# A change to a kernel

A Trainium2 kernel in Tile for eight cores. Each change is traced through the code before it is run; then its result is given, and at the end why.

## The inputs

From the reference program:

~~~python
D_MODEL = 1024
BATCH = 1
SEQ = 1024
DEPTH = 1
CHUNK = 64
A_HEADS = 8
A_KV_HEADS = 2
A_HEAD_DIM = 64
A_GROUP = A_HEADS // A_KV_HEADS
A_WINDOW = 128
A_WIN_CHUNKS = A_WINDOW // CHUNK
A_KEYS = A_WIN_CHUNKS * CHUNK
B_HEADS = 4
B_HEAD_DIM = 128
CONV_WIDTH = 4
PEER_HEADS = 8
N_KEYS = 128
N_EXPERTS = N_KEYS * N_KEYS
PEER_QUERY_DIM = 256
PEER_TOPK = 16
PEER_TOKEN_BLOCK = 128
LN_EPS = 1e-5
NORM_EPS = 1e-6
DN_ALPHA = (2 * DEPTH) ** 0.25
DN_BETA = (8 * DEPTH) ** -0.25
A_Q_W = A_HEADS * A_HEAD_DIM
A_KV_W = A_KV_HEADS * A_HEAD_DIM
B_W = B_HEADS * B_HEAD_DIM
MIX_WIDTH = A_Q_W + B_W
IN_WIDTHS = (A_Q_W, A_KV_W, A_KV_W, 3 * B_W, B_W, B_HEADS, B_HEADS)
IN_PROJ_W = sum(IN_WIDTHS)
IN_SPLITS = tuple(int(s) for s in np.cumsum(IN_WIDTHS)[:-1])
kernel_name = 'hybrid_swa_gdn_peer_deepnorm'
~~~

The reference program's inputs, by name, type and shape, before any split over the cores:

~~~text
x: bfloat16 [1, 1024, 1024]
ln_in_g: bfloat16 [1024]
ln_in_b: bfloat16 [1024]
w_in: bfloat16 [1, 1024, 2824]
conv_w: bfloat16 [1, 4, 1536]
a_sinks: bfloat16 [1, 8]
b_a_log: bfloat16 [1, 4]
b_dt_bias: bfloat16 [1, 4]
b_norm_w: bfloat16 [1, 128]
w_out: bfloat16 [1, 1024, 1024]
ln1_g: bfloat16 [1, 1024]
ln1_b: bfloat16 [1, 1024]
w_query: bfloat16 [1, 1024, 2048]
sub_keys: bfloat16 [1, 8, 2, 128, 128]
expert_u: bfloat16 [1, 16384, 1024]
expert_v: bfloat16 [1, 16384, 1024]
ln2_g: bfloat16 [1, 1024]
ln2_b: bfloat16 [1, 1024]
~~~

## The kernel

This version passes the check below. Parts that the changes do not touch are left out, as marked.

~~~python
import numpy as np
import ml_dtypes
import concourse.bass as bass
import concourse.tile as tile
from concourse import mybir
BF = mybir.dt.bfloat16
F16 = mybir.dt.float16
F32 = mybir.dt.float32
I32 = mybir.dt.int32
ACT = mybir.ActivationFunctionType
OP = mybir.AluOpType
AX = mybir.AxisListType
GROUPS = [list(range(8))]
ALPHA = 2.0 ** 0.25
LN_EPS = 1e-5
NORM_EPS = 1e-6
# ... lines 17 to 22 left out
def _tables():
# ... lines 24 to 30 left out
    bias = [np.where(vis, -(2.0 ** -(h + 1)) * dist, -30000.0) for h in range(8)]
# ... lines 32 to 47 left out
    cb = np.concatenate(cols, axis=1).astype(np.float16)
# ... lines 49 to 55 left out
    for k, v in fparts.items():
        foff[k] = o
        o += v.shape[1]
        fcols.append(v)
    cf = np.concatenate(fcols, axis=1).astype(np.float32)
    ci = np.ascontiguousarray(np.broadcast_to(np.arange(128, dtype=np.int32)[None, :], (128, 128)))
    flag = np.ones((8, 128, 1), np.float32)
    flag[0] = 0.0
    mrow = np.zeros((8, 192), np.float32)
    mrow[0, :64] = -30000.0
    idt = np.eye(128).astype(np.float16)
    idb = np.concatenate([np.eye(128), np.broadcast_to(np.repeat(np.arange(128), 2)[None, :], (128, 256))], axis=1).astype(ml_dtypes.bfloat16)
    return idt, idb, cb, off, cf, foff, ci, flag, mrow.astype(np.float16)
def kernel(tc, ins, outs):
    nc = tc.nc
    V, S, G, T, D = nc.vector, nc.scalar, nc.gpsimd, nc.tensor, nc.sync
    idt_np, idb_np, cb_np, off, cf_np, foff, ci_np, flag_np, mrow_np = _tables()
    idt_d = nc.inline_tensor(idt_np, name="tab_idt")
    idb_d = nc.inline_tensor(idb_np, name="tab_idb")
    cb_d = nc.inline_tensor(cb_np, name="tab_cb")
# ... lines 76 to 81 left out
    w_out = ins["w_out"][0]
    wq = ins["w_query"][0]
    sk = ins["sub_keys"][0]
    eu = ins["expert_u"][0]
    ev = ins["expert_v"][0]
    pid = nc.partition_id()
    halo0 = ((pid + 7) & 7) * 128 + 64
    keep = tc.alloc_tile_pool(name="keep", bufs=1)
    ps = tc.alloc_tile_pool(name="ps", bufs=6, space=bass.MemoryType.PSUM)
    def pst(name, dt=F32, tag="p", n=512):
# ... lines 92 to 98 stand in the diff
    hT1 = keep.tile([128, 8, 128], F16, name="hT1")
    sel4 = keep.tile([128, 896], F16, name="sel4")
    idt = sel4[:, 384:512]
    idb = keep.tile([128, 384], BF, name="idb")
    identb = idb[:, 0:128]
    iota2 = idb[:, 128:384]
    mhalf = keep.tile([128, 16], F32, name="mhalf")
    one1 = keep.tile([128, 1], F32, name="one1")
    g2b = keep.tile([128, 2, 1024], BF, name="g2b")
    skT = keep.tile([128, 16, 128], BF, name="skT")
    cf = keep.tile([128, cf_np.shape[1]], F32, name="cf")
    ci = keep.tile([128, 128], I32, name="ci")
    colv = keep.tile([128, 80], F32, name="colv")
# ... lines 112 to 118 stand in the diff
    xh = wa.tile([64, 1024], BF, name="xh")
    vecs = wa.tile([128, 128], BF, name="vecs")
    G.memset(vecs[:], 0.0)
    D.dma_start(out=idb[:], in_=idb_d[:, :])
    D.dma_start(out=xo[:], in_=x[bass.ds(pid * 128, 128), :])
    D.dma_start(out=xh[:], in_=x[bass.ds(halo0, 64), :])
    for n, k in enumerate(("ln_in_g", "ln_in_b")):
        D.dma_start(out=vecs[8 * n:8 * n + 8, :], in_=ins[k][:].rearrange("(k p) -> k p", p=128))
    for n, k in enumerate(("ln1_g", "ln1_b")):
        D.dma_start(out=vecs[16 + 8 * n:24 + 8 * n, :], in_=ins[k][0].rearrange("(k p) -> k p", p=128))
    D.dma_start(out=vecs[32:80, :], in_=ins["conv_w"][0].rearrange("t (b p) -> (t b) p", p=128))
    D.dma_start(out=sel4[:, 384:512], in_=idt_d[:, :])
    flag = w1.tile([128, 1], F32, name="flag")
    mrow = w1.tile([1, 192], F16, name="mrow")
# ... lines 133 to 159 stand in the diff
        return cf[:, foff[k] + a:foff[k] + a + n]
    def b4(ap, n=4):
        return ap.unsqueeze(1).to_broadcast([128, n, 128])
    def rsq(out, in_, eps, scale=1.0):
        n, m = out.shape[0], out.shape[1]
        V.tensor_scalar(out, in_, scale, eps, OP.mult, OP.add)
        G.tensor_tensor(out, out, mhalf[0:n, 0:m], OP.pow)
    def stats(srcs, n, nm, pool, eps):
        st = pool.tile([n, 2, 6], F32, name="st" + nm)
        mv = pool.tile([n, 2], F32, name="mv" + nm)
        rs = pool.tile([n, 1], F32, name="rs" + nm)
        nb = pool.tile([n, 1], F32, name="nb" + nm)
        for i in range(2):
            V.bn_stats(st[:, i, :], srcs[i])
        V.bn_aggr(mv[:], fl(st[:]))
        rsq(rs[:], mv[:, 1:2], eps)
        V.scalar_tensor_tensor(nb[:], mv[:, 0:1], -1.0, rs[:], OP.mult, OP.mult)
        return mv, rs, nb
    S.preload_act_table_set("natural_log_exp_and_others")
    mvo, rso, nbo = stats([xo[:, 0:512], xo[:, 512:1024]], 128, "o", w1, LN_EPS)
    mvh, rsh, nbh = stats([xh[:, 0:512], xh[:, 512:1024]], 64, "h", w1, LN_EPS)
    xno = wa.tile([128, 1024], F16, name="xno")
    xnh = wa.tile([64, 1024], F16, name="xnh")
    V.tensor_scalar(xno[:], xo[:], mvo[:, 0:1], rso[:], OP.subtract, OP.mult)
    S.activation(xnh[:], xh[:], ACT.Identity, bias=nbh[:], scale=rsh[:])
# ... lines 185 to 209 stand in the diff
        for b in blks:
# ... lines 211 to 253 stand in the diff
        pcv = pst("pcv")
        for b in range(4):
            s = 4 * g + b
            for tp in range(4):
                T.matmul(pcv[:, 128 * b:128 * (b + 1)], xc[:, s, tp:tp + 128], dg[:, BLK[s], tp, :], start=tp == 0, stop=tp == 3)
# ... lines 259 to 279 stand in the diff
    fac = w1.tile([128, 24], F32, name="fac")
    def l2(o):
        V.tensor_tensor(sq[:, o:o + 4, :], qkv[:, o:o + 4, :], qkv[:, o:o + 4, :], OP.mult)
        V.tensor_reduce(ssq[:, o:o + 4], sq[:, o:o + 4, :], AX.X, OP.add)
        rsq(rq[:, o:o + 4], ssq[:, o:o + 4], NORM_EPS)
    qk = w1.tile([128, 4, 4, 128], F16, name="qk", tag="t4")
    wk = w1.tile([128, 4, 2, 128], F16, name="wk")
    kd = w1.tile([128, 4, 128], F16, name="kd")
    qkT = w1.tile([128, 4, 4, 128], F16, name="qkT")
    def scl(dst, o, f):
        V.tensor_tensor(dst, qkv[:, o:o + 4, :], f.unsqueeze(2).to_broadcast([128, 4, 128]), OP.mult)
    def tr4(n, eng):
        pt = pst("pt", F16)
        for h in range(4):
# ... lines 294 to 301 stand in the diff
    tr4(2, V.tensor_copy)
    scl(qk[:, 3, :, :], 4, fac[:, 12:16])
# ... lines 304 to 312 stand in the diff
        for k in range(8):
            T.matmul(pq[:, 128 * j:128 * (j + 1)], wat[:, k, 128 * j:128 * (j + 1)], hT[:, k, 64:192], start=k == 0, stop=k == 7)
    S.activation(fl(qa[:]), pq[:], ACT.Copy, scale=0.125)
    mT = w1.tile([128, 4, 128], F16, name="mT")
    inT = w1.tile([128, 4, 128], F16, name="inT")
    cnT = w1.tile([128, LEVELS, 4, 128], F16, name="cnT", tag="t8")
    dT = w1.tile([128, 4, 128], F16, name="dTl")
    dn = w1.tile([128, 4, 128], F16, name="dnl")
    pkk = pst("pkk")
    for h in range(4):
        T.matmul(pkk[:, 128 * h:128 * (h + 1)], qkT[:, 2, h, :], qkT[:, 3, h, :], start=True, stop=True)
    V.tensor_tensor(mT[:], pkk[:].rearrange("p (a b) -> p a b", a=4), decT[:], OP.mult)
    for l in range(3):
        V.tensor_tensor(cnT[:, l, :, :], mT[:], b4(C("lv", 128 * l)), OP.mult)
        if l == 0:
            V.tensor_tensor(dT[:], cnT[:, 0, :, :], b4(idt), OP.add)
    for l in range(3, LEVELS):
        G.tensor_tensor(cnT[:, l, :, :], mT[:], b4(C("lv", 128 * l)), OP.mult)
    pt = pst("ptd", F16)
    for h in range(4):
        T.transpose(pt[:, 128 * h:128 * (h + 1)], dT[:, h, :], idt)
    S.copy(fl(dn[:]), pt[:, 0:512])
    wa.release()
    wm = tc.alloc_tile_pool(name="wm", bufs=1, reuse_waits="tile")
    ka = wm.tile([128, 192], F16, name="ka")
    kk = wm.tile([128, 2, 192], F16, name="kk")
    va0 = wm.tile([128, 128], F16, name="va0")
    va1 = wm.tile([64, 128], F16, name="va1")
    nws = wm.tile([128, 128], F16, name="nws")
    zw = wm.tile([128, 4, 128], F16, name="zw")
    prh = []
    mx = wm.tile([128, 8], F32, name="mx")
    nmx = wm.tile([128, 8], F32, name="nmx")
    esk = wm.tile([128, 8], F32, name="esk")
    den = wm.tile([128, 8], F32, name="den")
    prT = wm.tile([128, 8, 128], F16, name="prT")
    prT2 = wm.tile([64, 8, 128], F16, name="prT2")
    yt = wm.tile([128, 1024], F16, name="yt")
    yT = wm.tile([128, 8, 128], F16, name="yT")
    bia = C("bias", 0, 1536).rearrange("p (h e) -> p h e", h=8)
    def f_ka():
# ... lines 354 to 357 left out
    def f_kk():
# ... lines 359 to 362 left out
    def f_va():
# ... lines 364 to 367 left out
    def f_vb():
# ... lines 369 to 372 left out
    def f_q0():
# ... lines 374 to 376 left out
    def f_q1():
        scl(qk[:, 0, :, :], 0, fac[:, 0:4])
        tr4(0, S.copy)
    def f_q2():
        scl(qk[:, 1, :, :], 0, fac[:, 4:8])
        tr4(1, S.copy)
    def f_in():
# ... lines 384 to 388 left out
    def f_v():
        for h in range(4):
            S.activation(wk[:, h, 0, :], qkv[:, 8 + h, :], ACT.Copy, scale=beta[:, h:h + 1])
    def f_kbe():
        for h in range(4):
            S.activation(wk[:, h, 1, :], qkv[:, 4 + h, :], ACT.Copy, scale=fac[:, 16 + h:17 + h])
    def f_kd():
        for h in range(4):
            G.tensor_scalar(kd[:, h, :], qkv[:, 4 + h, :], fac[:, 20 + h:21 + h], None, OP.mult)
    def f_zw():
        V.tensor_scalar(nws[:], nw[:], 1.0 / ALPHA, None, OP.mult)
        V.tensor_tensor(zw[:], zs[:].rearrange("p (h d) -> p h d", h=4), b4(nws[:]), OP.mult)
    def f_att(g2):
        def f():
            if g2 == 0:
                prh.append(w1.tile([128, 8, 192], F16, name="pr", tag="t4"))
            pr = prh[0]
            p_ = pst("psc", tag="q")
            h0 = 4 * (g2 // 2) + g2 % 2
            for u in range(2):
                h = h0 + 2 * u
                r = slice(64 * (h % 2), 64 * (h % 2) + 64)
                o_ = p_[:, 192 * u:192 * (u + 1)]
                T.matmul(o_, idt, bia[:, h, :], start=True, stop=False)
                T.matmul(o_, C("ones")[0:1, :], mrow[:], start=False, stop=False)
                T.matmul(o_, qa[r, h // 2, :], kk[r, h // 4, :], start=False, stop=True)
            hs = slice(h0, h0 + 3, 2)
            V.tensor_reduce(mx[:, hs], p_[:, 0:384].rearrange("p (u e) -> p u e", u=2), AX.X, OP.max)
            V.tensor_tensor(mx[:, hs], mx[:, hs], small[:, hs], OP.max)
            V.tensor_scalar(nmx[:, hs], mx[:, hs], -1.0, None, OP.mult)
            V.tensor_tensor(esk[:, hs], small[:, hs], nmx[:, hs], OP.add)
            for u in range(2):
                h = h0 + 2 * u
                S.activation(pr[:, h, :], p_[:, 192 * u:192 * u + 192], ACT.Exp, bias=nmx[:, h:h + 1], accum_out=den[:, h:h + 1])
        return f
    def f_den():
        S.activation(esk[:], esk[:], ACT.Exp)
        V.tensor_tensor(den[:], den[:], esk[:], OP.add)
        V.tensor_scalar(den[:], den[:], ALPHA, None, OP.mult)
        V.reciprocal(den[:], den[:])
    def f_prT(n):
        def f():
            pt = pst("ptp", F16)
            if n == 0:
                for h in range(8):
                    T.transpose(pt[:, 128 * h:128 * (h + 1)], prh[0][:, h, 0:128], idt)
                V.tensor_copy(fl(prT[:]), pt[:])
            else:
                for h in range(8):
                    T.transpose(pt[0:64, 128 * h:128 * (h + 1)], prh[0][:, h, 128:192], idt)
                S.copy(fl(prT2[:]), pt[0:64, :])
        return f
    def f_pv():
# ... lines 442 to 446 left out
        V.tensor_tensor(yt[:, 0:512].rearrange("p (h d) -> p h d", h=8), pya[:].rearrange("p (h d) -> p h d", h=8),
                        den[:].unsqueeze(2).to_broadcast([128, 8, 64]), OP.mult)
    def f_yT():
        pt = pst("pyT", F16)
        for k in range(4):
            T.transpose(pt[:, 128 * k:128 * (k + 1)], yt[:, 128 * k:128 * (k + 1)], idt)
        S.copy(fl(yT[:, 0:4, :]), pt[:, 0:512])
    def f_sk(m):
        def f():
            pt = pst("psk", BF)
            for n in range(8):
                T.transpose(pt[:, 128 * n:128 * (n + 1)], skn[:, 8 * m + n, :], identb)
            (S.copy if m else V.tensor_copy)(fl(skT[:, 8 * m:8 * m + 8, :]), pt[:])
# ... lines 460 to 474 stand in the diff
            f()
        done[0] += n
    wqs = keep.tile([128, 8, 2048], BF, name="wqs", tag="b1")
    for k in range(8):
        D.dma_start(out=wqs[:, k, :], in_=wq[128 * k:128 * (k + 1), :])
    cp = (V.tensor_copy, S.copy)
    cur = [(dT[:, 2 * g:2 * g + 2, :], dn[:, 2 * g:2 * g + 2, :]) for g in range(2)]
    for l in range(1, LEVELS):
        ys = []
        for g in range(2):
            py = pst("py")
            for h in range(2):
                T.matmul(py[:, 128 * h:128 * (h + 1)], cnT[:, l, 2 * g + h, :], cur[g][1][:, h, :], start=True, stop=False)
                T.matmul(py[:, 128 * h:128 * (h + 1)], idt, idt, start=False, stop=True)
            y = wm.tile([128, 2, 128], F16, name="y%d%d" % (g, l % 2))
            cp[g](fl(y[:]), py[:, 0:256])
            ys.append(y)
        fill(1)
        new = []
        for g in range(2):
# ... lines 495 to 499 left out
                    T.matmul(pn[:, 256 + 128 * h:256 + 128 * (h + 1)], cur[g][0][:, h, :], ys[g][:, h, :], start=True, stop=True)
            nx = wm.tile([128, 2, 2, 128], F16, name="nx%d%d" % (g, l % 2))
            w = 256 if last else 512
            cp[g](nx[:].rearrange("p a b c -> p (a b c)")[:, 0:w], pn[:, 0:w])
            new.append((nx[:, 0, :, :], nx[:, 1, :, :]))
        cur = new
# ... lines 506 to 635 stand in the diff
    tk = w2.tile([128, 8192], F32, name="tk", tag="gr")
    pos = [0]
    def carve(words, dt, pat=None, **kw):
        a = tk[:, pos[0]:pos[0] + words]
        pos[0] += words
        if dt != F32:
            a = a.bitcast(dt)
        return a.rearrange(pat, **kw) if pat else a
    qT = carve(1024, F16, "p (a b) -> p a b", a=16)
    for m in range(4):
        pq = pst("pqq")
        for n in range(4):
            c0 = 128 * (4 * m + n)
            for k in range(8):
                T.matmul(pq[:, 128 * n:128 * (n + 1)], wqs[:, k, c0:c0 + 128], hT1[:, k, :], start=k == 0, stop=k == 7)
        (S.copy if m % 2 else V.tensor_copy)(fl(qT[:, 4 * m:4 * m + 4, :]), pq[:])
    act = keep.tile([128, 16, 1024], BF, name="act", tag="b1")
    ohb = keep.tile([128, 6, 1024], BF, name="ohb", tag="b2")
    for e in range(4):
        D.dma_start(out=vs[:, 4 * e:4 * e + 4, :], in_=ev[512 * e:512 * (e + 1), :].rearrange("(i p) d -> p i d", p=128))
    for n, k in enumerate(("ln2_g", "ln2_b")):
        D.dma_start(out=g2b[:, n, :], in_=ins[k][0:1, :].to_broadcast([128, 1024]))
# ... lines 658 to 660 left out
        for n in range(4):
            T.matmul(pq[:, 128 * n:128 * (n + 1)], qT[:, 4 * m + n, :], skT[:, 4 * m + n, :], start=True, stop=True)
        V.scalar_tensor_tensor(sp[:, 4 * m:4 * m + 4, :].bitcast(I32), pq[:].bitcast(I32).rearrange("p (a b) -> p a b", a=4), -128, b4(ci[:]), OP.bitwise_and, OP.bitwise_or)
    groups = [(i, hf) for i in range(16) for hf in range(2)]
    gd = [0]
    def sgroup(n):
# ... lines 667 to 673 stand in the diff
    sp2 = carve(512, F32, "p (a b) -> p a b", a=4)
    for n in range(16):
        V.max(v16[:, n, 0:8], sp[:, n, :])
        V.match_replace(sp2[:, n % 4, :], v16[:, n, 0:8], sp[:, n, :], -3.0e38)
        V.max(v16[:, n, 8:16], sp2[:, n % 4, :])
    ix = carve(256, I32)
    ixf = carve(256, F32)
    V.tensor_scalar(ix, fl(v16).bitcast(I32), 127, None, OP.bitwise_and)
# ... lines 682 to 685 left out
    V.tensor_scalar(i1m, xx[:, :, 0, :], 128.0, None, OP.mult)
# ... lines 687 to 689 left out
    for eng, dst, A, B in ((G, cid, i1m, xx[:, :, 1, :]), (V, cand, vv[:, :, 0, :], vv[:, :, 1, :])):
        o = 0
        for a, n in PAIRS:
            eng.tensor_tensor(dst[:, :, o:o + n], A[:, :, a:a + 1].to_broadcast([128, 8, n]), B[:, :, 0:n], OP.add)
            o += n
        eng.tensor_tensor(dst[:, :, o:o + 8], A[:, :, 8:16], B[:, :, 0:1].to_broadcast([128, 8, 8]), OP.add)
    G.tensor_copy(cidi, cid)
    cm = carve(8, F32)
    V.tensor_scalar(cm, cand[:, :, 0], 0.25, None, OP.add)
    V.tensor_tensor(cand, cand, cm.unsqueeze(2).to_broadcast([128, 8, NCAND]), OP.subtract)
# ... lines 700 to 708 left out
    ci16 = fl(c16).bitcast(I32)
# ... lines 710 to 714 left out
    sgroup(10)
    S.activation(ge, c16, ACT.Exp)
    V.tensor_reduce(gz, ge, AX.X, OP.add)
    V.reciprocal(gz, gz)
    V.tensor_tensor(sel[:, 2, :].rearrange("p (a b) -> p a b", a=8), ge, gz.unsqueeze(2).to_broadcast([128, 8, 16]), OP.mult)
    sgroup(1)
    pt = pst("psel", tag="q")
    for n in range(3):
        T.transpose(pt[:, 128 * n:128 * (n + 1)], sel[:, n, :], CF("ident"))
    selT = keep.tile([128, 3, 128], BF, name="selT")
    V.tensor_copy(fl(selT[:]), pt[:, 0:384])
    sgroup(1)
    NB = 8
    for b in range(128 // NB):
# ... lines 729 to 735 left out
        V.tensor_tensor(o1, io, sl(0), OP.is_equal)
        V.tensor_tensor(o1, o1, sl(2), OP.mult)
        for q4 in range(NB // 4):
            pG = pst("pG", tag="q")
            for u in range(4):
                tl = 4 * q4 + u
# ... lines 742 to 748 stand in the diff
        cc.wait_inc(cc.sems[0], inc, acquire=[gr[:]])
    sgroup(32 - gd[0])
    pso = w2.tile([128, 2, 8, 512], BF, name="pso", tag="gs")
    psr = hAll[:].rearrange("p r k t -> p (r k t)").rearrange("p (n r f) -> p n r f", n=2, r=8).bitcast(BF)
    pf = []
    def fsum(n):
        p_ = pst("pf", tag="q")
        for j in range(4):
            T.matmul(p_[:], hT1[:, 4 * n + j, :], sel4[:, 384 - 128 * j:896 - 128 * j], start=j == 0, stop=False)
        for r in range(8):
            T.matmul(p_[:], identb, psr[:, n, r, :], start=False, stop=r == 7)
        pf.append(p_)
    for n in range(2):
        for tb in range(8):
            if n == 0:
                a_ = act[:, :, 128 * tb:128 * (tb + 1)]
                V.tensor_tensor(a_, a_, gr[:, tb, :, :], OP.mult)
# ... lines 766 to 768 left out
            S.activation(pso[:, n, tb, :], pv_[:], ACT.Copy, scale=1.0 / ALPHA)
            if n == 1 and tb == 5:
                fsum(0)
        with tc.collective(replica_groups=GROUPS, shared_outs=[psr[:, n, :, :]], sems=1) as cc:
            inc = cc.remote_dma_broadcast_einops(psr[:, n, :, :], pso[:, n, :, :], remote_sem=cc.sems[0], rearrange="R P S F -> S P R F")
            cc.wait_inc(cc.sems[0], inc, acquire=[psr[:, n, :, :]])
    fsum(1)
    tl = w2.tile([128, 2048], F16, name="tl", tag="vs")
    on = tl[:, 0:1024]
    ob = tl[:, 1024:2048].bitcast(BF)
# ... lines 779 to 793 stand in the diff
~~~

## The check

Each version is built for the chip and then run in the instruction-level simulator with its race detector on. The run must end, and the outputs must be finite and agree with the reference within bounds. A version can fail by a data race, a semaphore race, a deadlock, NaN or inf, wrong values, a read of memory that it has not written, or a refusal by the build. The simulator fills memory that was never written with NaN and refuses most reads of bytes that still belong to an earlier tile. Tile gives a tile its slot at its first write; tiles of one tag take their slots in the order in which the code first writes them, while other ready work may be reordered; a deadlock over slots is found when the kernel is built.

## Change 1, to the kernel above

~~~diff
--- before.py
+++ after.py
@@ -92,7 +92,7 @@
         return ps.tile([128, n if dt == F32 else 2 * n], dt, name=name, tag=tag, bufs=2 if tag == "q" else 6)
     def fl(ap):
         return ap.rearrange("p a b -> p (a b)")
-    uT = keep.tile([128, 8, 2048], BF, name="uT")
+    uT = keep.tile([128, 16, 8, 128], BF, name="uT")
     hAll = keep.tile([128, 8, 8, 128], F16, name="hAll")
     wb = keep.tile([128, 8, 2056], BF, name="wb", tag="b1")
     wat = keep.tile([128, 8, 768], BF, name="wat", tag="b2")
@@ -112,7 +112,6 @@
     G.memset(sel4[:], 0.0)
     G.memset(mhalf[:], -0.5)
     G.memset(one1[:], 1.0)
-    un = tc.alloc_tile_pool(name="un", bufs=3)
     w1 = tc.alloc_tile_pool(name="w1", bufs=1)
     wa = tc.alloc_tile_pool(name="wa", bufs=1)
     xo = wa.tile([128, 1024], BF, name="xo")
@@ -133,27 +132,30 @@
     D.dma_start(out=flag[:], in_=flag_d[bass.ds(pid, 1), :, :].rearrange("o p f -> (o p) f"))
     def wload(t, c0, c1, base):
         D.dma_start(out=t[:, :, c0 - base:c1 - base], in_=w_in[:, c0:c1].rearrange("(k p) c -> p k c", p=128))
-    wload(wb, 2304, 2824, 768)
     wload(wb, 1280, 1792, 768)
+    wload(wb, 2816, 2824, 768)
     small = w1.tile([128, 16], BF, name="small")
     D.dma_start(out=small[:, 8:12], in_=ins["b_a_log"][0:1, :].to_broadcast([128, 4]))
     D.dma_start(out=small[:, 12:16], in_=ins["b_dt_bias"][0:1, :].to_broadcast([128, 4]))
     D.dma_start(out=cf[:], in_=cf_d[:, :])
+    cb = w1.tile([128, cb_np.shape[1]], F16, name="cb")
     wload(wb, 768, 1280, 768)
-    cb = w1.tile([128, cb_np.shape[1]], F16, name="cb")
     D.dma_start(out=cb[:, 0:off["bias"]], in_=cb_d[:, 0:off["bias"]])
     wload(wb, 1792, 2304, 768)
     wload(wat, 0, 768, 0)
     D.dma_start(out=small[:, 0:8], in_=ins["a_sinks"][0:1, :].to_broadcast([128, 8]))
     D.dma_start(out=mrow[:], in_=mrow_d[bass.ds(pid, 1), :])
+    wload(wb, 2304, 2816, 768)
     D.dma_start(out=cb[:, off["bias"]:], in_=cb_d[:, off["bias"]:])
     nw = w1.tile([128, 128], BF, name="nw")
     D.dma_start(out=nw[:], in_=ins["b_norm_w"][0:1, :].to_broadcast([128, 128]))
+    for e in range(4):
+        D.dma_start(out=uT[:, 4 * e:4 * e + 4, :, :].rearrange("p e k c -> p e (k c)"), in_=eu[512 * e:512 * (e + 1), :].rearrange("(e p) d -> p e d", p=128))
+    wo = w1.tile([128, 8, 1024], BF, name="wo")
+    D.dma_start(out=wo[:], in_=w_out[:, :].rearrange("(k p) d -> p k d", p=128))
     skn = w1.tile([128, 16, 128], BF, name="skn")
     D.dma_start(out=skn[:], in_=sk[:, :, :, :].rearrange("h p n c -> n (h p) c"))
     D.dma_start(out=ci[:], in_=ci_d[:, :])
-    wo = w1.tile([128, 8, 1024], BF, name="wo")
-    D.dma_start(out=wo[:], in_=w_out[:, :].rearrange("(k p) d -> p k d", p=128))
     def C(k, a=0, n=128):
         return cb[:, off[k] + a:off[k] + a + n]
     def CF(k, a=0, n=128):
@@ -185,25 +187,19 @@
     pv = pst("pv", BF)
     T.transpose(pv[:, 0:128], vecs[:], identb)
     V.tensor_copy(colv[:], pv[:, 0:80])
-    colf = w1.tile([128, 16], F32, name="colf")
-    V.tensor_scalar(colf[:], colv[:, 0:16], flag[:], None, OP.mult)
     hT = w1.tile([128, 8, 192], F16, name="hT")
-    po = pst("po", F16)
-    ph = pst("ph", F16)
+    ph = [pst("ph", F16), pst("ph", F16)]
     for k in range(8):
-        T.transpose(po[:, 128 * k:128 * (k + 1)], xno[:, 128 * k:128 * (k + 1)], idt)
+        T.transpose(ph[k // 4][:, 192 * (k % 4) + 64:192 * (k % 4) + 192], xno[:, 128 * k:128 * (k + 1)], idt)
     for k in range(8):
-        T.transpose(ph[:, 64 * k:64 * (k + 1)], xnh[:, 128 * k:128 * (k + 1)], sel4[0:64, 384:448])
+        T.transpose(ph[k // 4][:, 192 * (k % 4):192 * (k % 4) + 64], xnh[:, 128 * k:128 * (k + 1)], sel4[0:64, 384:448])
     for k in range(8):
-        if k < 5:
-            V.tensor_scalar(hT[:, k, 64:192], po[:, 128 * k:128 * (k + 1)], colv[:, k:k + 1], colv[:, 8 + k:9 + k], OP.mult, OP.add)
+        src = ph[k // 4][:, 192 * (k % 4):192 * (k % 4) + 192]
+        if k % 2 == 0:
+            V.tensor_scalar(hT[:, k, :], src, colv[:, k:k + 1], colv[:, 8 + k:9 + k], OP.mult, OP.add)
         else:
-            S.activation(hT[:, k, 64:192], po[:, 128 * k:128 * (k + 1)], ACT.Identity, bias=colv[:, 8 + k:9 + k], scale=colv[:, k:k + 1])
-    for k in range(8):
-        if k < 4:
-            S.activation(hT[:, k, 0:64], ph[:, 64 * k:64 * (k + 1)], ACT.Identity, bias=colf[:, 8 + k:9 + k], scale=colf[:, k:k + 1])
-        else:
-            V.tensor_scalar(hT[:, k, 0:64], ph[:, 64 * k:64 * (k + 1)], colf[:, k:k + 1], colf[:, 8 + k:9 + k], OP.mult, OP.add)
+            S.activation(hT[:, k, :], src, ACT.Identity, bias=colv[:, 8 + k:9 + k], scale=colv[:, k:k + 1])
+    V.tensor_scalar(hT[:, :, 61:64], hT[:, :, 61:64], flag[:], None, OP.mult)
     dg = wa.tile([128, 12, 4, 128], BF, name="dg")
     BLK = [4, 5, 6, 7, 0, 1, 2, 3, 8, 9, 10, 11]
     def mkdg(blks):
@@ -211,43 +207,14 @@
             for tp in range(4):
                 n = 12 * tp + b
                 V.tensor_scalar(dg[:, b, tp, :], identb, colv[:, 32 + n:33 + n], None, OP.mult)
-    pab, pz = pst("pab"), pst("pz")
-    for k in range(8):
-        T.matmul(pab[:, 0:8], hT[:, k, 64:192], wb[:, k, 2048:2056], start=k == 0, stop=k == 7)
-    for k in range(8):
-        T.matmul(pz[:], hT[:, k, 64:192], wb[:, k, 1536:2048], start=k == 0, stop=k == 7)
-    zraw = wa.tile([128, 512], F32, name="zraw")
-    ab = w1.tile([128, 8], F32, name="ab")
-    V.tensor_copy(ab[:], pab[:, 0:8])
-    S.copy(zraw[:], pz[:])
-    gt = w1.tile([128, 8, 4], F32, name="gt")
-    eal = w1.tile([128, 4], F32, name="eal")
-    beta = w1.tile([128, 4], F32, name="beta")
-    S.activation(eal[:], small[:, 8:12], ACT.Exp)
-    V.tensor_tensor(gt[:, 0, :], ab[:, 0:4], small[:, 12:16], OP.add)
-    V.tensor_scalar(gt[:, 1, :], gt[:, 0, :], -1.0, None, OP.mult)
-    V.tensor_tensor(gt[:, 1, :], gt[:, 1, :], gt[:, 0, :], OP.max)
-    S.activation(gt[:, 5, :], ab[:, 4:8], ACT.Exp, scale=-1.0)
-    S.activation(gt[:, 2, :], gt[:, 1, :], ACT.Exp, scale=-1.0)
-    S.activation(gt[:, 2, :], gt[:, 2, :], ACT.Ln, bias=one1[:])
-    mkdg(BLK[0:2])
-    V.scalar_tensor_tensor(gt[:, 3, :], gt[:, 0, :], 0.0, gt[:, 2, :], OP.max, OP.add)
-    V.scalar_tensor_tensor(gt[:, 4, :], gt[:, 3, :], -1.0, eal[:], OP.mult, OP.mult)
-    V.tensor_scalar(gt[:, 5, :], gt[:, 5, :], 1.0, None, OP.add)
-    V.reciprocal(beta[:], gt[:, 5, :])
-    gg = gt[:, 4, :]
-    gu = wa.tile([128, 4, 128], F32, name="gu")
-    for h in range(4):
-        V.tensor_scalar(gu[:, h, :], CF("up"), gg[:, h:h + 1], None, OP.mult)
-    mkdg(BLK[2:4])
     xc = wa.tile([128, 12, 131], F16, name="xc")
-    def chan(n3):
+    def chan(n2):
         pc = pst("pc")
-        for b in range(3):
-            c0 = 128 * BLK[3 * n3 + b]
+        for b in range(2):
+            c0 = 128 * BLK[2 * n2 + b]
             for k in range(8):
                 T.matmul(pc[:, 131 * b:131 * (b + 1)], wb[:, k, c0:c0 + 128], hT[:, k, 61:192], start=k == 0, stop=k == 7)
-        (S.copy if n3 % 2 else V.tensor_copy)(fl(xc[:, 3 * n3:3 * n3 + 3, :]), pc[:, 0:393])
+        (S.copy if n2 % 2 else V.tensor_copy)(fl(xc[:, 2 * n2:2 * n2 + 2, :]), pc[:, 0:262])
     qkv = w1.tile([128, 12, 128], F16, name="qkv")
     zs = w1.tile([128, 512], F16, name="zs")
     def conv(g):
@@ -259,21 +226,44 @@
         S.activation(fl(qkv[:, BLK[4 * g]:BLK[4 * g] + 4, :]), pcv[:], ACT.Silu)
     eg = w1.tile([128, 16], F32, name="eg")
     decT = w1.tile([128, 4, 128], F16, name="decT")
+    ab = w1.tile([128, 8], F32, name="ab")
+    gt = w1.tile([128, 8, 4], F32, name="gt")
+    eal = w1.tile([128, 4], F32, name="eal")
+    beta = w1.tile([128, 4], F32, name="beta")
+    gu = wa.tile([128, 4, 128], F32, name="gu")
+    gg = gt[:, 4, :]
+    mkdg(BLK[0:4])
     chan(0)
-    chan(1)
-    pg = pst("pg")
-    T.matmul(pg[:, 0:4], CF("tri"), gg, start=True, stop=True)
-    T.matmul(pg[:, 4:8], CF("up"), gg, start=True, stop=True)
-    T.matmul(pg[:, 8:12], CF("cm", 0), gg, start=True, stop=True)
-    T.matmul(pg[:, 12:16], CF("cm", 128), gg, start=True, stop=True)
-    S.activation(eg[:], pg[:, 0:16], ACT.Exp)
-    pd = pst("pd")
-    for h in range(4):
-        T.matmul(pd[:, 128 * h:128 * (h + 1)], gu[:, h, :], CF("tri"), start=True, stop=True)
-    S.activation(fl(decT[:]), pd[:], ACT.Exp)
-    conv(0)
-    mkdg(BLK[4:8])
-    chan(2)
+    pab = pst("pab")
+    for k in range(8):
+        T.matmul(pab[:, 0:8], hT[:, k, 64:192], wb[:, k, 2048:2056], start=k == 0, stop=k == 7)
+    with tc.manual_schedule(engines={mybir.EngineType.Activation}):
+        V.tensor_copy(ab[:], pab[:, 0:8])
+        S.activation(eal[:], small[:, 8:12], ACT.Exp)
+        V.tensor_tensor(gt[:, 0, :], ab[:, 0:4], small[:, 12:16], OP.add)
+        V.tensor_scalar(gt[:, 1, :], gt[:, 0, :], -1.0, None, OP.mult)
+        V.tensor_tensor(gt[:, 1, :], gt[:, 1, :], gt[:, 0, :], OP.max)
+        S.activation(gt[:, 5, :], ab[:, 4:8], ACT.Exp, scale=-1.0)
+        S.activation(gt[:, 2, :], gt[:, 1, :], ACT.Exp, scale=-1.0)
+        S.activation(gt[:, 2, :], gt[:, 2, :], ACT.Ln, bias=one1[:])
+        chan(1)
+        V.scalar_tensor_tensor(gt[:, 3, :], gt[:, 0, :], 0.0, gt[:, 2, :], OP.max, OP.add)
+        V.scalar_tensor_tensor(gt[:, 4, :], gt[:, 3, :], -1.0, eal[:], OP.mult, OP.mult)
+        pg = pst("pg")
+        T.matmul(pg[:, 0:4], CF("tri"), gg, start=True, stop=True)
+        T.matmul(pg[:, 4:8], CF("up"), gg, start=True, stop=True)
+        T.matmul(pg[:, 8:12], CF("cm", 0), gg, start=True, stop=True)
+        T.matmul(pg[:, 12:16], CF("cm", 128), gg, start=True, stop=True)
+        for h in range(4):
+            V.tensor_scalar(gu[:, h, :], CF("up"), gg[:, h:h + 1], None, OP.mult)
+        pd = pst("pd")
+        for h in range(4):
+            T.matmul(pd[:, 128 * h:128 * (h + 1)], gu[:, h, :], CF("tri"), start=True, stop=True)
+        S.activation(eg[:], pg[:, 0:16], ACT.Exp)
+        S.activation(fl(decT[:]), pd[:], ACT.Exp)
+        conv(0)
+    V.tensor_scalar(gt[:, 5, :], gt[:, 5, :], 1.0, None, OP.add)
+    V.reciprocal(beta[:], gt[:, 5, :])
     sq = wa.tile([128, 8, 128], F16, name="sq")
     ssq = w1.tile([128, 8], F32, name="ssq")
     rq = w1.tile([128, 8], F32, name="rq")
@@ -294,8 +284,6 @@
             T.transpose(pt[:, 128 * h:128 * (h + 1)], qk[:, n, h, :], idt)
         eng(fl(qkT[:, n, :, :]), pt[:, 0:512])
     l2(4)
-    chan(3)
-    conv(1)
     V.tensor_copy(fac[:, 8:12], rq[:, 4:8])
     V.tensor_tensor(fac[:, 12:16], rq[:, 4:8], beta[:], OP.mult)
     scl(qk[:, 2, :, :], 4, fac[:, 8:12])
@@ -304,9 +292,18 @@
     tr4(3, S.copy)
     V.tensor_tensor(fac[:, 16:20], fac[:, 12:16], eg[:, 0:4], OP.mult)
     V.tensor_tensor(fac[:, 20:24], rq[:, 4:8], eg[:, 4:8], OP.mult)
+    chan(2)
+    mkdg(BLK[4:8])
+    chan(3)
+    conv(1)
+    chan(4)
     mkdg(BLK[8:12])
+    chan(5)
     conv(2)
-    S.activation(zs[:], zraw[:], ACT.Silu)
+    pz = pst("pz")
+    for k in range(8):
+        T.matmul(pz[:], hT[:, k, 64:192], wb[:, k, 1536:2048], start=k == 0, stop=k == 7)
+    S.activation(zs[:], pz[:], ACT.Silu)
     qa = w1.tile([128, 4, 128], F16, name="qa")
     pq = pst("pq")
     for j in range(4):
@@ -460,15 +457,15 @@
         return f
     def f_u(e):
         def f():
-            ut = un.tile([128, 1024], BF, name="ut")
-            D.dma_start(out=ut[:], in_=eu[128 * e:128 * (e + 1), :])
-            pt = pst("pu", BF)
-            for k in range(8):
-                T.transpose(pt[:, 128 * k:128 * (k + 1)], ut[:, 128 * k:128 * (k + 1)], identb)
-            (S.copy if e % 2 else V.tensor_copy)(uT[:, :, 128 * e:128 * (e + 1)], pt[:].rearrange("p (k b) -> p k b", k=8))
+            for m in range(2):
+                pt = pst("pu", BF)
+                for k in range(4):
+                    T.transpose(pt[:, 128 * k:128 * (k + 1)], uT[:, e, 4 * m + k, :], identb)
+                (S.copy if m else V.tensor_copy)(fl(uT[:, e, 4 * m:4 * m + 4, :]), pt[:, 0:512])
         return f
-    fills = [f_v, f_kd, f_ka, f_q0, f_kbe, f_q1, f_kk, f_va, f_q2, f_vb, f_in, f_att(0), f_att(1), f_zw, f_att(2), f_att(3), f_den,
-             f_prT(0), f_prT(1), f_pv, f_yT, f_sk(0), f_sk(1)] + [f_u(e) for e in range(16)]
+    fills = [f_v, f_kd, f_ka, f_q0, f_kbe, f_q1, f_kk, f_va, f_q2, f_vb, f_in, f_zw, f_att(0), f_att(1), f_att(2), f_att(3)]
+    late = [f_u(0), f_den, f_prT(0), f_prT(1), f_u(1), f_u(2), f_pv, f_u(3), f_yT, f_sk(0), f_sk(1)]
+    rest = [f_u(e) for e in range(4, 16)]
     done = [0]
     def fill(n):
         for f in fills[done[0]:done[0] + n]:
@@ -506,130 +503,134 @@
         fill(2)
     def DT(h):
         return cur[h // 2][0][:, h % 2, :]
-    wkc = wm.tile([128, 4, 2, 128], F16, name="wkc")
-    for hh in range(2):
-        pw = pst("pw")
-        for h in range(2):
-            T.matmul(pw[:, 256 * h:256 * (h + 1)], DT(2 * hh + h), fl(wk[:, 2 * hh + h, :, :]), start=True, stop=True)
-        cp[hh](wkc[:, 2 * hh:2 * hh + 2, :, :].rearrange("p a b c -> p (a b c)"), pw[:])
-    aT = wm.tile([128, 2, 4, 128], F16, name="aT")
-    a0 = wm.tile([128, 4, 128], F16, name="a0")
-    b0 = wm.tile([128, 4, 128], F16, name="b0")
-    for n in (2, 1, 0):
-        c = (0, 1, 0)[n]
-        r = slice(64 * c, 64 * c + 64)
-        pa = pst("pa")
-        for h in range(4):
-            l_, r_ = (wkc[r, h, 1, :], kd[r, h, :]) if n < 2 else (kd[r, h, :], wkc[r, h, 1, :])
-            T.matmul(pa[:, 128 * h:128 * (h + 1)], l_, r_, start=True, stop=True)
-        if n == 2:
-            pb = pst("pb")
+    ET = mybir.EngineType
+    with tc.manual_schedule(engines={ET.PE, ET.Activation, ET.DVE}):
+        wkc = wm.tile([128, 4, 2, 128], F16, name="wkc")
+        for hh in range(2):
+            pw = pst("pw")
+            for h in range(2):
+                T.matmul(pw[:, 256 * h:256 * (h + 1)], DT(2 * hh + h), fl(wk[:, 2 * hh + h, :, :]), start=True, stop=True)
+            cp[hh](wkc[:, 2 * hh:2 * hh + 2, :, :].rearrange("p a b c -> p (a b c)"), pw[:])
+        aT = wm.tile([128, 2, 4, 128], F16, name="aT")
+        a0 = wm.tile([128, 4, 128], F16, name="a0")
+        b0 = wm.tile([128, 4, 128], F16, name="b0")
+        for n in (2, 1, 0):
+            c = (0, 1, 0)[n]
+            r = slice(64 * c, 64 * c + 64)
+            pa = pst("pa")
             for h in range(4):
-                T.matmul(pb[:, 128 * h:128 * (h + 1)], kd[0:64, h, :], wkc[0:64, h, 0, :], start=True, stop=True)
-            S.copy(fl(b0[:]), pb[:])
-        for h in range(4):
-            o_ = aT[:, c, h, :] if n < 2 else a0[:, h, :]
-            V.scalar_tensor_tensor(o_, idt, eg[:, 8 + 4 * c + h:9 + 4 * c + h], pa[:, 128 * h:128 * (h + 1)], OP.mult, OP.subtract)
-        if n == 1:
-            atb = wm.tile([128, 1024], F16, name="atb")
-            pat = pst("pat")
+                l_, r_ = (wkc[r, h, 1, :], kd[r, h, :]) if n < 2 else (kd[r, h, :], wkc[r, h, 1, :])
+                T.matmul(pa[:, 128 * h:128 * (h + 1)], l_, r_, start=True, stop=True)
+            if n == 2:
+                pb = pst("pb")
+                for h in range(4):
+                    T.matmul(pb[:, 128 * h:128 * (h + 1)], kd[0:64, h, :], wkc[0:64, h, 0, :], start=True, stop=True)
+                S.copy(fl(b0[:]), pb[:])
             for h in range(4):
-                T.matmul(pat[:, 128 * h:128 * (h + 1)], a0[:, h, :], aT[:, 1, h, :], start=True, stop=True)
-            S.copy(atb[:, 0:512], pat[:])
-            pbt = pst("pbt")
-            for h in range(4):
-                T.matmul(pbt[:, 128 * h:128 * (h + 1)], kd[64:128, h, :], wkc[64:128, h, 0, :], start=True, stop=False)
-                T.matmul(pbt[:, 128 * h:128 * (h + 1)], aT[:, 1, h, :], b0[:, h, :], start=False, stop=True)
-            V.tensor_copy(atb[:, 512:1024], pbt[:])
-            sAll = hAll[:].rearrange("p r k t -> p r (k t)")
-            with tc.collective(replica_groups=GROUPS, shared_outs=[sAll], sems=1) as cc:
-                inc = cc.remote_dma_broadcast_einops(sAll, atb[:], remote_sem=cc.sems[0], repeat="R p f -> S p R f")
-                cc.wait_inc(cc.sems[0], inc, acquire=[sAll])
-    kcT = wm.tile([128, 4, 128], F16, name="kcT")
-    pkc = pst("pkc")
-    for h in range(4):
-        T.matmul(pkc[:, 128 * h:128 * (h + 1)], wk[:, h, 1, :], DT(h), start=True, stop=True)
-    S.copy(fl(kcT[:]), pkc[:])
-    fill(23 + 6 - done[0])
-    pm = []
-    for n in range(2):
-        p_ = pst("pm", tag="q")
-        for j in range(4):
-            T.matmul(p_[:], hT[:, 4 * n + j, 64:192], sel4[:, 384 - 128 * j:896 - 128 * j], start=j == 0, stop=False)
-        for k in range(4):
-            T.matmul(p_[:], yT[:, k, :], wo[:, k, 512 * n:512 * (n + 1)], start=False, stop=False)
-        pm.append(p_)
-    st = w1.tile([128, 8, 512], F16, name="sstate", tag="t8")
-    V.memset(st[:, 0, :], 0.0)
-    S.copy(st[:, 1, :], sAll[:, 0, 512:1024])
-    for r in range(1, 7):
-        for g in range(2):
-            pS = pst("pS")
-            for h in range(2):
-                hs = slice(256 * g + 128 * h, 256 * g + 128 * (h + 1))
-                T.matmul(pS[:, 128 * h:128 * (h + 1)], idt, sAll[:, r, 512 + 256 * g + 128 * h:512 + 256 * g + 128 * (h + 1)], start=True, stop=False)
-                T.matmul(pS[:, 128 * h:128 * (h + 1)], sAll[:, r, hs], st[:, r, hs], start=False, stop=True)
-            cp[g](st[:, r + 1, 256 * g:256 * (g + 1)], pS[:, 0:256])
-    so = wm.tile([128, 2, 512], F16, name="so")
-    pidv = nc.vector.partition_id()
-    V.tensor_copy(so[:, 0, :], st[:, bass.ds(pidv, 1), :].rearrange("p o f -> p (o f)"))
-    pS = pst("pS1")
-    for h in range(4):
-        hs = slice(128 * h, 128 * (h + 1))
-        T.matmul(pS[:, hs], idt, b0[:, h, :], start=True, stop=False)
-        T.matmul(pS[:, hs], aT[:, 0, h, :], so[:, 0, hs], start=False, stop=True)
-    S.copy(so[:, 1, :], pS[:])
-    pvn = pst("pvn")
-    pot = pst("pot")
-    vn = wm.tile([128, 4, 128], F16, name="vn")
-    for c in range(2):
-        r = slice(64 * c, 64 * c + 64)
+                o_ = aT[:, c, h, :] if n < 2 else a0[:, h, :]
+                V.scalar_tensor_tensor(o_, idt, eg[:, 8 + 4 * c + h:9 + 4 * c + h], pa[:, 128 * h:128 * (h + 1)], OP.mult, OP.subtract)
+            if n == 1:
+                atb = wm.tile([128, 1024], F16, name="atb")
+                pat = pst("pat")
+                for h in range(4):
+                    T.matmul(pat[:, 128 * h:128 * (h + 1)], a0[:, h, :], aT[:, 1, h, :], start=True, stop=True)
+                S.copy(atb[:, 0:512], pat[:])
+                pbt = pst("pbt")
+                for h in range(4):
+                    T.matmul(pbt[:, 128 * h:128 * (h + 1)], kd[64:128, h, :], wkc[64:128, h, 0, :], start=True, stop=False)
+                    T.matmul(pbt[:, 128 * h:128 * (h + 1)], aT[:, 1, h, :], b0[:, h, :], start=False, stop=True)
+                V.tensor_copy(atb[:, 512:1024], pbt[:])
+                sAll = hAll[:].rearrange("p r k t -> p r (k t)")
+                with tc.collective(replica_groups=GROUPS, shared_outs=[sAll], sems=1) as cc:
+                    inc = cc.remote_dma_broadcast_einops(sAll, atb[:], remote_sem=cc.sems[0], repeat="R p f -> S p R f")
+                    cc.wait_inc(cc.sems[0], inc, acquire=[sAll])
+        kcT = wm.tile([128, 4, 128], F16, name="kcT")
+        pkc = pst("pkc")
+        for h in range(4):
+            T.matmul(pkc[:, 128 * h:128 * (h + 1)], wk[:, h, 1, :], DT(h), start=True, stop=True)
+        S.copy(fl(kcT[:]), pkc[:])
+        fill(len(fills) - done[0])
+        for f in late:
+            f()
+        pm = []
+        for n in range(2):
+            p_ = pst("pm", tag="q")
+            for j in range(4):
+                T.matmul(p_[:], hT[:, 4 * n + j, 64:192], sel4[:, 384 - 128 * j:896 - 128 * j], start=j == 0, stop=False)
+            for k in range(4):
+                T.matmul(p_[:], yT[:, k, :], wo[:, k, 512 * n:512 * (n + 1)], start=False, stop=False)
+            pm.append(p_)
+        st = w1.tile([128, 8, 512], F16, name="sstate", tag="t8")
+        V.memset(st[:, 0, :], 0.0)
+        S.copy(st[:, 1, :], sAll[:, 0, 512:1024])
+        for r in range(1, 7):
+            for g in range(2):
+                pS = pst("pS")
+                for h in range(2):
+                    hs = slice(256 * g + 128 * h, 256 * g + 128 * (h + 1))
+                    T.matmul(pS[:, 128 * h:128 * (h + 1)], idt, sAll[:, r, 512 + 256 * g + 128 * h:512 + 256 * g + 128 * (h + 1)], start=True, stop=False)
+                    T.matmul(pS[:, 128 * h:128 * (h + 1)], sAll[:, r, hs], st[:, r, hs], start=False, stop=True)
+                cp[g](st[:, r + 1, 256 * g:256 * (g + 1)], pS[:, 0:256])
+        so = wm.tile([128, 2, 512], F16, name="so")
+        pidv = nc.vector.partition_id()
+        V.tensor_copy(so[:, 0, :], st[:, bass.ds(pidv, 1), :].rearrange("p o f -> p (o f)"))
+        pS = pst("pS1")
         for h in range(4):
             hs = slice(128 * h, 128 * (h + 1))
-            T.matmul(pvn[r, hs], kcT[:, h, r], so[:, c, hs], start=True, stop=True)
-    V.scalar_tensor_tensor(vn[:], pvn[:].rearrange("p (a b) -> p a b", a=4), -1.0, wkc[:, :, 0, :], OP.mult, OP.add)
-    for h in range(4):
-        hs = slice(128 * h, 128 * (h + 1))
+            T.matmul(pS[:, hs], idt, b0[:, h, :], start=True, stop=False)
+            T.matmul(pS[:, hs], aT[:, 0, h, :], so[:, 0, hs], start=False, stop=True)
+        S.copy(so[:, 1, :], pS[:])
+        pvn = pst("pvn")
+        pot = pst("pot")
+        vn = wm.tile([128, 4, 128], F16, name="vn")
         for c in range(2):
             r = slice(64 * c, 64 * c + 64)
-            T.matmul(pot[r, hs], qkT[:, 1, h, r], so[:, c, hs], start=True, stop=False, skip_group_check=True)
-        T.matmul(pot[:, hs], inT[:, h, :], vn[:, h, :], start=False, stop=True, skip_group_check=True)
-    osq = wm.tile([128, 128], F32, name="osq")
-    oss = wm.tile([128, 4], F32, name="oss")
-    for h in range(4):
-        S.activation(osq[:], pot[:, 128 * h:128 * (h + 1)], ACT.Square, accum_out=oss[:, h:h + 1])
-    oz = wm.tile([128, 512], F32, name="oz")
-    V.tensor_tensor(oz[:], pot[:], fl(zw[:]), OP.mult)
-    rsq(oss[:], oss[:], NORM_EPS, 1.0 / 128)
-    for h in range(4):
-        V.tensor_scalar(yt[:, 512 + 128 * h:640 + 128 * h], oz[:, 128 * h:128 * (h + 1)], oss[:, h:h + 1], None, OP.mult)
-    pt = pst("pyT2", F16)
-    for k in range(4, 8):
-        T.transpose(pt[:, 128 * (k - 4):128 * (k - 3)], yt[:, 128 * k:128 * (k + 1)], idt)
-    V.tensor_copy(fl(yT[:, 4:6, :]), pt[:, 0:256])
-    S.copy(fl(yT[:, 6:8, :]), pt[:, 256:512])
-    for n in range(2):
+            for h in range(4):
+                hs = slice(128 * h, 128 * (h + 1))
+                T.matmul(pvn[r, hs], kcT[:, h, r], so[:, c, hs], start=True, stop=True)
+        V.scalar_tensor_tensor(vn[:], pvn[:].rearrange("p (a b) -> p a b", a=4), -1.0, wkc[:, :, 0, :], OP.mult, OP.add)
+        for h in range(4):
+            hs = slice(128 * h, 128 * (h + 1))
+            for c in range(2):
+                r = slice(64 * c, 64 * c + 64)
+                T.matmul(pot[r, hs], qkT[:, 1, h, r], so[:, c, hs], start=True, stop=False, skip_group_check=True)
+            T.matmul(pot[:, hs], inT[:, h, :], vn[:, h, :], start=False, stop=True, skip_group_check=True)
+        osq = wm.tile([128, 128], F32, name="osq")
+        oss = wm.tile([128, 4], F32, name="oss")
+        for h in range(4):
+            S.activation(osq[:], pot[:, 128 * h:128 * (h + 1)], ACT.Square, accum_out=oss[:, h:h + 1])
+        oz = wm.tile([128, 512], F32, name="oz")
+        V.tensor_tensor(oz[:], pot[:], fl(zw[:]), OP.mult)
+        rsq(oss[:], oss[:], NORM_EPS, 1.0 / 128)
+        for h in range(4):
+            V.tensor_scalar(yt[:, 512 + 128 * h:640 + 128 * h], oz[:, 128 * h:128 * (h + 1)], oss[:, h:h + 1], None, OP.mult)
+        pt = pst("pyT2", F16)
         for k in range(4, 8):
-            T.matmul(pm[n][:], yT[:, k, :], wo[:, k, 512 * n:512 * (n + 1)], start=False, stop=k == 7)
-    mv1, rs1, nb1 = stats([pm[0][:], pm[1][:]], 128, "1", wm, LN_EPS / ALPHA ** 2)
-    hn1 = wm.tile([128, 1024], F16, name="hn1")
-    V.tensor_scalar(hn1[:, 0:512], pm[0][:], mv1[:, 0:1], rs1[:], OP.subtract, OP.mult)
-    S.activation(hn1[:, 512:1024], pm[1][:], ACT.Identity, bias=nb1[:], scale=rs1[:])
-    pt = pst("ph1", F16)
-    for k in range(8):
-        T.transpose(pt[:, 128 * k:128 * (k + 1)], hn1[:, 128 * k:128 * (k + 1)], idt)
-    for k in range(8):
-        if k < 5:
-            V.tensor_scalar(hT1[:, k, :], pt[:, 128 * k:128 * (k + 1)], colv[:, 16 + k:17 + k], colv[:, 24 + k:25 + k], OP.mult, OP.add)
-        else:
-            S.activation(hT1[:, k, :], pt[:, 128 * k:128 * (k + 1)], ACT.Identity, bias=colv[:, 24 + k:25 + k], scale=colv[:, 16 + k:17 + k])
+            T.transpose(pt[:, 128 * (k - 4):128 * (k - 3)], yt[:, 128 * k:128 * (k + 1)], idt)
+        V.tensor_copy(fl(yT[:, 4:6, :]), pt[:, 0:256])
+        S.copy(fl(yT[:, 6:8, :]), pt[:, 256:512])
+        for n in range(2):
+            for k in range(4, 8):
+                T.matmul(pm[n][:], yT[:, k, :], wo[:, k, 512 * n:512 * (n + 1)], start=False, stop=k == 7)
+        mv1, rs1, nb1 = stats([pm[0][:], pm[1][:]], 128, "1", wm, LN_EPS / ALPHA ** 2)
+        hn1 = wm.tile([128, 1024], F16, name="hn1")
+        V.tensor_scalar(hn1[:, 0:512], pm[0][:], mv1[:, 0:1], rs1[:], OP.subtract, OP.mult)
+        S.activation(hn1[:, 512:1024], pm[1][:], ACT.Identity, bias=nb1[:], scale=rs1[:])
+        pt = pst("ph1", F16)
+        for k in range(8):
+            T.transpose(pt[:, 128 * k:128 * (k + 1)], hn1[:, 128 * k:128 * (k + 1)], idt)
+        for k in range(8):
+            if k < 5:
+                V.tensor_scalar(hT1[:, k, :], pt[:, 128 * k:128 * (k + 1)], colv[:, 16 + k:17 + k], colv[:, 24 + k:25 + k], OP.mult, OP.add)
+            else:
+                S.activation(hT1[:, k, :], pt[:, 128 * k:128 * (k + 1)], ACT.Identity, bias=colv[:, 24 + k:25 + k], scale=colv[:, 16 + k:17 + k])
     with tc.collective(replica_groups=GROUPS, shared_outs=[sAll], sems=1) as cc:
         inc = cc.remote_dma_broadcast_einops(sAll, fl(hT1[:]), remote_sem=cc.sems[0], repeat="R p f -> S p R f")
         cc.wait_inc(cc.sems[0], inc, acquire=[sAll])
-    fill(len(fills) - done[0])
+    for f in rest:
+        f()
     wm.release()
     w1.release()
-    un.release()
     w2 = tc.alloc_tile_pool(name="w2", bufs=1, reuse_waits="tile")
     vs = w2.tile([128, 16, 1024], BF, name="vs", tag="vs")
     gs = w2.tile([128, 8, 16, 128], BF, name="gs", tag="gs")
@@ -667,7 +668,7 @@
         for i, hf in groups[gd[0]:gd[0] + n]:
             pu = pst("pSu")
             for k in range(8):
-                T.matmul(pu[:], uT[:, k, 128 * i:128 * (i + 1)], hAll[:, 4 * hf:4 * hf + 4, k, :], start=k == 0, stop=k == 7)
+                T.matmul(pu[:], uT[:, i, k, :], hAll[:, 4 * hf:4 * hf + 4, k, :], start=k == 0, stop=k == 7)
             S.activation(act[:, i, 512 * hf:512 * (hf + 1)], pu[:], ACT.Gelu)
         gd[0] += n
     v16 = carve(256, F32, "p (a b) -> p a b", a=16)
@@ -742,7 +743,8 @@
                 T.matmul(pG[:, 128 * u:128 * (u + 1)], o2[:, tl // 2, :, tl % 2], o1[:, tl // 2, :, tl % 2], start=True, stop=True)
             tt = t0 + 4 * q4
             S.copy(gs[:, :, :, tt:tt + 4].rearrange("p c i t -> p (c i) t"), pG[:].rearrange("p (t i) -> p i t", t=4))
-        sgroup(1)
+        if b % 3:
+            sgroup(1)
     gr = w2.tile([128, 8, 16, 128], BF, name="gr", tag="gr")
     with tc.collective(replica_groups=GROUPS, shared_outs=[gr[:]], sems=1) as cc:
         inc = cc.remote_dma_broadcast_einops(gr[:].rearrange("p r i t -> p r (i t)"), gs[:].rearrange("p r i t -> p r (i t)"), remote_sem=cc.sems[0], rearrange="R P S F -> S P R F")
@@ -779,15 +781,18 @@
     fin = w2.tile([128, 2, 8, 512], BF, name="fin", tag="gr")
     mv2, rs2, nb2 = stats([pf[0][:], pf[1][:]], 128, "2", w2, LN_EPS / ALPHA ** 2)
     od = outs[0][0].rearrange("(r p) d -> p r d", p=128)
+    with tc.collective(replica_groups=GROUPS, shared_outs=[fin[:]], sems=2) as cc:
+        inc = []
+        for n in range(2):
+            c = slice(512 * n, 512 * (n + 1))
+            S.activation(on[:, c], pf[n][:], ACT.Identity, bias=nb2[:], scale=rs2[:])
+            V.tensor_tensor(on[:, c], on[:, c], g2b[:, 0, c], OP.mult)
+            V.tensor_tensor(ob[:, c], on[:, c], g2b[:, 1, c], OP.add)
+            inc.append(cc.remote_dma_broadcast_einops(fin[:, n, :, :], ob[:, c], remote_sem=cc.sems[n], repeat="R p f -> S p R f"))
+        for n in range(2):
+            cc.wait_inc(cc.sems[n], inc[n], acquire=[fin[:, n, :, :]])
     for n in range(2):
-        c = slice(512 * n, 512 * (n + 1))
-        S.activation(on[:, c], pf[n][:], ACT.Identity, bias=nb2[:], scale=rs2[:])
-        V.tensor_tensor(on[:, c], on[:, c], g2b[:, 0, c], OP.mult)
-        V.tensor_tensor(ob[:, c], on[:, c], g2b[:, 1, c], OP.add)
-        with tc.collective(replica_groups=GROUPS, shared_outs=[fin[:, n, :, :]], sems=1) as cc:
-            inc = cc.remote_dma_broadcast_einops(fin[:, n, :, :], ob[:, c], remote_sem=cc.sems[0], repeat="R p f -> S p R f")
-            cc.wait_inc(cc.sems[0], inc, acquire=[fin[:, n, :, :]])
-        D.dma_start(out=od[:, :, c], in_=fin[:, n, :, :])
+        D.dma_start(out=od[:, :, 512 * n:512 * (n + 1)], in_=fin[:, n, :, :])
     w2.release()
     ps.release()
     keep.release()
~~~

### Trace

1. Hunks in order.
 - `uT` goes from [128, 8, 2048] to [128, 16, 8, 128], BF; pool `un` goes.
 - Loads: `wb` columns are cut differently; four bulk DMAs fill `uT`; `wo` goes before `skn`.
 - `hT`: `po`/`ph` become two `ph` banks holding 192 columns per k; `colf` goes; a flag multiply on columns 61:64 is added.
 - `chan` does 2 blocks instead of 3; `zraw` goes and `pz` moves late; the gate block moves under `tc.manual_schedule` for Activation.
 - The chan calls for groups 1 and 2, `mkdg(BLK[4:8])` and `conv(1)` move after the k work.
 - `f_u` transposes in place; `fills` is split into `fills`, `late`, `rest`.
 - The delta-rule, output and norm part is put under `manual_schedule` for PE, Activation and DVE.
 - `sgroup` indexes `uT[:, i, k, :]`; `sgroup(1)` runs only when `b % 3`.
 - The last exchange becomes one collective with two semaphores and compute in its body.

2. `wb` coverage. The loads are 1280–1792, 2816–2824, 768–1280, 1792–2304 and 2304–2816, with base 768. Their union is 768–2824, which is 2056 columns, the width of `wb`. `pab` reads 2048:2056 (source 2816–2824) and `pz` reads 1536:2048 (source 2304–2816). Every column has a writer.

3. `uT` contents. For e=0 the DMA writes elements 0..3, with source `"(e p) d -> p e d"`, so uT[p,e,k,c] = eu[128e+p, 128k+c]. The trips e=0..3 cover 0..15. Both sides are [128,4,1024], and the SBUF side steps partitions only in dim 0. In `f_u(e)`, m=0 transposes k=0..3 into `pt[:,0:512]` and copies back to `uT[:, e, 0:4, :]`; m=1 does k=4..7. Could the copy overwrite a block not yet transposed? The copy reads all four results of `pt`, so it follows its four transposes, and the halves are disjoint. The result is uT[c,e,k,p] = eu[128e+p,128k+c], the old `uT[:, k, 128*i:...]`. `late` holds e=0,1,2,3 and `rest` holds 4..15, so each element is transposed exactly once before `sgroup`.

4. `ph` geometry. An F16 tile from `pst` has 1024 columns, one 2 KiB bank. For k=0 the halo takes 0:64 and own rows 64:192; for k=3 the range is 576:768; k=4 starts bank two at 0. All starts are even and runs are even, so the 2-byte transpose pairs are aligned words as the Trainium skill's PSUM page wants. The transposes overwrite, so a cleared `has_written` bit loses nothing.

5. VectorE takes even k and ScalarE odd k from the same bank. Reads by two engines of one bank and quadrant collide on silicon, according to that page. Tile's bank tracker serializes same-bank pairs of two engines within one tensor, so this is ordered.

6. The halo on core 0. Formerly columns 0:64 of `hT` were zeroed by `colf`; now only 61:64 are. Who reads 0:61? `chan` reads `hT[:, k, 61:192]`, three history columns for width 4, all flagged. `pab`, `pz`, `pq` and `pm` read 64:192. The remaining consumers are the attention keys and values, whose bodies are left out. Core 0's row is source tokens 960..1023, so values are finite and normalised. The score adds `mrow`, with `mrow[0, :64] = -30000.0`; those exponentials are 0 against a row maximum that includes visible keys, and 0 times a finite value is 0. The old zeroed keys needed the same mask, since exp(0) would have counted. No value changes.

7. The flag multiply is exactly in place, with `flag` a [128,1] F32 scalar. Its inputs come from both engines, and Tile orders it before the `chan` reads at 61.

8. `chan` by hand. n2=0 does BLK[0:2] = 4,5 into `xc[:,0:2]`; n2=1 does 6,7; n2=5 does 10,11 into `xc[:,10:12]`. The PSUM use is 262 of 512 words. `conv(0)` needs xc 0:4, from chan(0) and chan(1), and dg 4..7 from `mkdg(BLK[0:4])`. `conv(1)` follows chan(2), chan(3) and `mkdg(BLK[4:8])`; `conv(2)` follows chan(4), chan(5) and `mkdg(BLK[8:12])`. The k work (`l2(4)`, `scl(..., 4, ...)`) reads only qkv 4:8, which `conv(0)` wrote. `f_v` reads 8:12 after conv(2).

9. Gates. `gt[:,5]` is exponentiated inside the block; the add and `reciprocal(beta)` follow it, before `fac[:, 12:16]` reads `beta`. `gg` is a view of `gt[:,4]`, written before the `pg` matmuls. `gu` is written before `pd`. `zs` now comes straight from `pz` by Silu, with no `zraw`, before `f_zw`.

10. ACT order in the first manual block: eal, gt5, gt2, Ln, chan(1) copy, eg, decT, Silu. Each input is produced by code above it. PSUM slots of tag p in write order are pv, ph, ph, pc, pab, pc, then pg, pd, pcv; these last three need pv, ph and ph back. Those are read by `colv` and the `hT` writes, earlier in code. No cycle.

11. `fills` has 16 entries. The level loop takes three per trip; LEVELS is left out. If 15 have run, `fill(len(fills) - done[0])` runs f_att(3); if more than 16 were asked for, the slice is empty. Either way all 16 precede `late`. In `late`, f_den comes after all four attentions, f_prT after it, f_pv after both prT, f_yT next, then `pm` reads yT 0:4. `wk` and `kd` come from the first fills, before `wkc`. `pr` shares tag t4 with `qk`, whose transposes in f_q1 and f_q2 precede f_att(0).

12. Slots in the second block. Could fixed PE order wait for something later? Tag q has two slots: the `psc` tiles come before both `pm` tiles, and `late` takes tag p in all printed bodies; f_pv's allocation is left out but precedes `pm`. Both `pm` stay live to `hn1`, and nothing takes q between. Tag p live sets are small: pS1, pvn and pot at most. `st` (t8) follows the last use of `cnT`. Fixing three engines to code order cannot make a cycle when every producer and releaser lies above its user.

13. The state collective inside that block reads `atb`, written above it by ACT and DVE, and `sAll` is first read by `S.copy(st[:, 1, :], ...)` after `acquire=[sAll]`. The ACT wait there depends on the peers' sends, which stand above that copy in the code and do not wait for it. Pool work in the block (`rsq`) comes later. How the construct treats a nested collective is not shown.

14. `sgroup`: b%3 is nonzero for 10 of 16 trips, and `sgroup(32 - gd[0])` completes 32 before `psr` overwrites `hAll` and before `act` is used. Only the timing moves.

15. Final exchange. Semaphore 0 serves n=0 and semaphore 1 serves n=1, so neither wait can be met by the other transfer. Both waits follow both sends, and each has its own `acquire`. `tl` in tag vs is first written inside the body; its slot needs only the earlier matmuls on `vs`. `fin` needs `gr` released, whose readers are the earlier products. The sends follow `ob`, and the output DMAs follow the acquires. Compute in a collective body is new, but its inputs `pf`, `rs2`, `nb2` and `g2b` all precede it.

16. Space: 6 KiB of `un`, plus `colf` and `zraw`, are freed and nothing grows. Pools are released as wm, w1, without `un`, in stack order.

17. Weighing: no race, slot cycle or wrong index was found. The riskiest new access is the in-place transpose of `uT`, closed by the copy's dependence on all four transposes through `pt`; next is the unzeroed halo, closed by `mrow`. Residual doubt lies in the two manual schedules and the collective body with compute. The forecast is a pass.

Verdict before the run: it passes the check (chance of passing: 72 in 100).

### Result

The version passed the check.

## Why change 1 passed

A near version read memory that it had not written, or went out of bounds:

~~~text
concourse.bass_interp.WorkerFailure: Worker process crashed during simulation: 1 (exit code 1), 2 (exit code 1), 3 (exit code 1), 4 (exit code 1), 5 (exit code 1), 6 (exit code 1), 7 (exit code 1), 8 (exit code 1)
Worker 1 raised RuntimeError: Attempt to read data for sbuf tensor esk_600 (id: 74) accessed memory that's potentially conflicting with
- xh_131 (line 118, id: 21)
(The other workers' errors are in this exception's `raised`, and on stderr.)
~~~

From that version to this one:

~~~diff
--- before.py
+++ after.py
@@ -550,4 +550,5 @@
             T.matmul(pkc[:, 128 * h:128 * (h + 1)], wk[:, h, 1, :], DT(h), start=True, stop=True)
         S.copy(fl(kcT[:]), pkc[:])
+        fill(len(fills) - done[0])
         for f in late:
             f()
~~~

The easiest place to break was the split of the fill list. `fills` now has 16 entries and ends in `f_att(3)`, while `f_den` heads the attention tail in `late`. The level loop calls `fill(1)` and `fill(2)`, three entries a trip, over `range(1, LEVELS)`. LEVELS is not printed; if five trips run, 15 entries are consumed and `f_att(3)` remains. `fill(len(fills) - done[0])` before `for f in late:` runs whatever remains; the old kernel had `fill(23 + 6 - done[0])` in that place.

The near version differs by that one line. For `g2 == 3`, `h0` is 5 and `hs` is `slice(5, 8, 2)`, so `esk` columns 5 and 7 stay unwritten when `f_att(3)` is skipped. `f_den` then reads all eight columns: `S.activation(esk[:], esk[:], ACT.Exp)`. The message names a read of `esk_600` in conflict with `xh_131`. `xh` belongs to pool `wa`, which is released before `wm`, the pool of `esk`, is allocated; the bytes without a write are therefore still `xh`'s. That exactly these two columns were hit is likely but not shown, since the message names no columns.

The deciding rule is the checker's, shown here by the message: most reads of bytes that still belong to an earlier tile are refused, and this activation's read of `esk` is one of them.

The trace in hindsight. The forecast was right. Step 11 decided it: it counts 16 fills, three per trip, and has the drain call run `f_att(3)` "If 15 have run", before `late` reads `esk`. It rested on the unprinted LEVELS but treated the other case too. Step 17 ranked the in-place transpose of `uT` as riskiest and did not name this line. Steps 6, 12 and 13 leaned on left-out lines or on the unseen builder: the attention key and value bodies, the allocation in `f_pv`, and a collective nested in a manual schedule. The pass settles for the simulator that the two manual schedules and the collective body with compute build and run; no run on a chip is shown.

To carry over. When a list of deferred work is split and a later part consumes what the earlier part writes, check that the earlier part is drained in full before the later one starts, counting how many entries the loop has taken.
